# A change to a kernel

A Trainium2 kernel in raw Bass. Each change is traced through the code before it is run; then its result is given, and at the end why.

## The inputs

From the reference program:

~~~python
D_MODEL = 1024
BATCH = 1
SEQ = 1024
DEPTH = 1
LRU_WIDTH = D_MODEL
LRU_BLOCK_W = 256
LRU_BLOCKS = LRU_WIDTH // LRU_BLOCK_W
CONV_W = 4
LRU_C = 8.0
N_HEADS = 8
HEAD_DIM = D_MODEL // N_HEADS
ATTN_WIDTH = N_HEADS * HEAD_DIM
Q_BLOCK = 128
N_GROUPS = 4
EXPERTS_PER_GROUP = 8
N_EXPERTS = N_GROUPS * EXPERTS_PER_GROUP
TOP_K = 2
D_EXPERT = D_MODEL // 2
ROUTE_BLOCK = 128
EPS = 1e-6
IN_WIDTHS = (LRU_WIDTH, LRU_WIDTH, ATTN_WIDTH, ATTN_WIDTH, ATTN_WIDTH, N_HEADS, D_MODEL, D_MODEL)
IN_WIDTH = sum(IN_WIDTHS)
kernel_name = 'hybrid_rglru_fox_hmoe'
_drawn_inputs = setup_inputs
def setup_inputs(seed: int = 0) -> dict:
    key = jax.random.key(seed)
    ks = jax.random.split(key, 23)
    f32 = jnp.float32
    def nrm(k, shape, fan_in):
        return jax.random.normal(k, shape, f32) * (fan_in ** -0.5)
    u = jax.random.uniform(ks[9], (DEPTH, LRU_WIDTH), f32, minval=0.9, maxval=0.999)
    a0 = u ** (1.0 / LRU_C)
    return {
        'x': jax.random.normal(ks[0], (BATCH, SEQ, D_MODEL), f32),
        'g_mix': 1.0 + 0.05 * jax.random.normal(ks[1], (DEPTH, D_MODEL), f32),
        'w_in': nrm(ks[2], (DEPTH, D_MODEL, IN_WIDTH), D_MODEL),
        'conv_w': nrm(ks[3], (DEPTH, CONV_W, LRU_WIDTH), CONV_W),
        'conv_b': 0.02 * jax.random.normal(ks[4], (DEPTH, LRU_WIDTH), f32),
        'w_rg_a': nrm(ks[5], (DEPTH, LRU_BLOCKS, LRU_BLOCK_W, LRU_BLOCK_W), LRU_BLOCK_W),
        'b_rg_a': 0.02 * jax.random.normal(ks[6], (DEPTH, LRU_WIDTH), f32),
        'w_rg_x': nrm(ks[7], (DEPTH, LRU_BLOCKS, LRU_BLOCK_W, LRU_BLOCK_W), LRU_BLOCK_W),
        'b_rg_x': 0.02 * jax.random.normal(ks[8], (DEPTH, LRU_WIDTH), f32),
        'lru_lambda': jnp.log(a0) - jnp.log1p(-a0),
        'b_forget': 2.0 + 0.1 * jax.random.normal(ks[10], (DEPTH, N_HEADS), f32),
        'w_lru_out': nrm(ks[11], (DEPTH, LRU_WIDTH, D_MODEL), LRU_WIDTH),
        'w_attn_out': nrm(ks[12], (DEPTH, ATTN_WIDTH, D_MODEL), ATTN_WIDTH),
        'w_out': nrm(ks[13], (DEPTH, D_MODEL, D_MODEL), D_MODEL),
        'g_ffn': 1.0 + 0.05 * jax.random.normal(ks[14], (DEPTH, D_MODEL), f32),
        'w_route_group': nrm(ks[15], (DEPTH, D_MODEL, N_GROUPS), D_MODEL),
        'b_route_group': 0.01 * jax.random.normal(ks[16], (DEPTH, N_GROUPS), f32),
        'w_route_expert': nrm(ks[17], (DEPTH, D_MODEL, N_EXPERTS), D_MODEL),
        'b_route_expert': 0.01 * jax.random.normal(ks[18], (DEPTH, N_EXPERTS), f32),
        'w_exp_gate': nrm(ks[19], (DEPTH, N_EXPERTS, D_MODEL, D_EXPERT), D_MODEL),
        'w_exp_up': nrm(ks[20], (DEPTH, N_EXPERTS, D_MODEL, D_EXPERT), D_MODEL),
        'w_exp_down': nrm(ks[21], (DEPTH, N_EXPERTS, D_EXPERT, D_MODEL), D_EXPERT),
        'g_final': 1.0 + 0.05 * jax.random.normal(ks[22], (D_MODEL,), f32),
    }
def setup_inputs(seed=0):
    import zlib
    import numpy as np
    out = dict(_drawn_inputs(seed))
    spreads = {}
    factors = {'b_rg_a': 24.215,
     'b_rg_x': 7.984,
     'b_forget': 120.216,
     'b_route_group': 5.589,
     'b_route_expert': 3.73}
    for name, (base, spread) in spreads.items():
        noise = np.random.default_rng([zlib.crc32(name.encode()), seed]).standard_normal(out[name].shape)
        drawn = base * np.exp(spread * noise) if base else spread * noise
        out[name] = jnp.asarray(drawn.astype(out[name].dtype))
    for name, factor in factors.items():
        out[name] = (out[name] * factor).astype(out[name].dtype)
    return out
~~~

## The kernel

This version passes the check below. Parts that the changes do not touch are left out, as marked.

~~~python
import concourse.bass as bass
from concourse import mybir
F32 = mybir.dt.float32
F32R = mybir.dt.float32r
I32 = mybir.dt.int32
U32 = mybir.dt.uint32
ALU = mybir.AluOpType
ACT = mybir.ActivationFunctionType
AX = mybir.AxisListType
P = 128
D = 1024
T = 1024
KD = D // P
NT = T // P
HALF = 512
NH = 8
HD = D // NH
WB = 256
CONV_W = 4
LRU_C = 8.0
EPS = 1e-6
NG = 4
EG = 8
NE = NG * EG
# ... lines 25 to 31 stand in the diff
class Map:
    def __init__(self, nc, start, end):
        self.nc, self.at, self.end = nc, start, end
    def put(self, name, shape, dt=F32):
        size = 4
        for n in shape[1:]:
            size *= n
        place = self.nc.alloc_sbuf_tensor_at(name, shape, dt, offset=self.at)
        self.at += (size + 31) // 32 * 32
        assert self.at <= self.end, (name, self.at, self.end)
        return place
class Steps:
    def __init__(self, engine, sem, start=0):
        self.engine, self.sem, self.start, self.n = engine, sem, start, 0
    def did(self, instruction):
        instruction.then_inc(self.sem, 1)
        self.n += 1
        self.engine.wait_ge(self.sem, self.start + self.n)
class Kernel:
    def __init__(self, nc, ins, out):
# ... lines 52 to 55 left out
        self.qk_d = dram("qk_d", (NH, P, 4, T))
        self.v_d = dram("v_d", (NH // 2, 2, P, NT, WB))
        self.sig_d = dram("sig_d", (2, KD, P, T))
        self.c_d = dram("c_d", (NH, 2, 4, T))
# ... lines 60 to 70 left out
        self.gm = fixed.put("gm", [P, KD])
        self.prm = fixed.put("prm", [P, KD, NPRM])
# ... lines 73 to 87 left out
        self.w_lo = [self.sem(f"w_lo{s}") for s in range(2)]
        self.w_first = [self.sem(f"w_first{s}") for s in range(2)]
        self.w_used = [self.sem(f"w_used{s}") for s in range(2)]
# ... lines 91 to 96 stand in the diff
        return self.stage_sems[-1]
    def stage(self, write, *args):
# ... lines 99 to 102 left out
    def work(self):
        return Map(self.nc, self.work_start, self.high)
    def load_block(self, eng, s, p, src):
        if type(p) is not int or p > 0:
            eng.wait_ge(self.w_used[s], p)
        eng.dma_start(self.w_raw[s][:, :, :], src).then_inc(self.w_loaded[s], 16)
    def split_hi(self, act, s, p):
        act.wait_ge(self.w_loaded[s], 16 * (p + 1))
        act.wait_ge(self.w_used[s], p)
        act.activation(self.w_h[s][:, :, :], self.w_raw[s][:, :, :], ACT.Copy).then_inc(self.w_hi[s], 1)
    def split_lo(self, dve, s, p):
        dve.wait_ge(self.w_hi[s], p + 1)
        dve.tensor_tensor(self.w_l[s][:, :, :], self.w_raw[s][:, :, :], self.w_h[s][:, :, :].bitcast(F32),
                          ALU.subtract).then_inc(self.w_lo[s], 1)
    def w_block(self, w, col):
        return w.rearrange("(k p) n -> p k n", p=P)[:, :, bass.ds(col, WB)]
    def product(self, pe, ps, s, c, chunks_in=None):
        wh, wl = (w[s][:, :, c * P:(c + 1) * P] for w in (self.w_h, self.w_l))
        for k in range(KD):
            if chunks_in is not None:
                pe.wait_ge(chunks_in, k + 1)
            for w, u, first, last in ((wh, self.uh, k == 0, False), (wh, self.ul, False, False),
                                      (wl, self.uh, False, k == KD - 1)):
                for h in range(2):
                    mm = pe.matmul(ps[:, h * HALF:(h + 1) * HALF], w[:, k, :], u[:, k, h * HALF:(h + 1) * HALF],
                                   start=first, stop=last)
        return mm
    def product_rows(self, pe, ps, s, tile, chunks_in=None):
        rows = slice(tile * P, (tile + 1) * P)
# ... lines 132 to 138 left out
    def norm_in(self):
        nc, k_ = self.nc, self
        work = self.work()
# ... lines 142 to 146 left out
        rows = work.put("na_rows", [P, P])
        e, w1, dw, ln, eq = (work.put(f"na_{n}", [P, KD]) for n in ("e", "w1", "dw", "ln", "eq"))
        x_loaded = [self.sem(f"na_x{t}") for t in range(NT)]
        prm_loaded, prm_mm, prm_turned = self.sem("na_prm"), self.sem("na_prm_mm"), self.sem("na_prm_turned")
# ... lines 151 to 153 left out
        sp_exp, sp_one, sp_ln, own = (self.sem(f"na_{n}") for n in ("sp_exp", "sp_one", "sp_ln", "own"))
# ... lines 155 to 158 left out
        turn = k_.ps[3][:, HALF:HALF + P]
        turn_v = turn.rearrange("p (v k) -> p k v", k=KD)
        with nc.Block() as block:
# ... lines 162 to 168 left out
            def _(act):
# ... lines 170 to 183 left out
                for h in range(2):
                    for k in range(KD):
                        act.wait_ge(turned, h * KD + k + 1)
                        act.activation(k_.uh[:, k, h * HALF:(h + 1) * HALF], k_.ps[k % 4][:, 0:HALF], ACT.Copy,
                                       scale=k_.gm[:, k:k + 1]).then_inc(high, 1)
# ... lines 189 to 201 left out
            def _(pe):
                pe.wait_ge(consts, 5)
                pe.wait_ge(prm_loaded, 16 * len(vectors))
                pe.transpose(turn, rows[:, :], k_.ident[:, :]).then_inc(prm_mm, 1)
# ... lines 206 to 214 left out
                        mm.then_inc(turned, 1)
            @block.vector
# ... lines 217 to 224 stand in the diff
                steps.did(dve.tensor_scalar(dw[:, :], w1[:, :], -1.0, None, ALU.add))
                steps.did(dve.tensor_scalar(eq[:, :], dw[:, :], 0.0, None, ALU.is_equal))
                steps.did(dve.tensor_tensor(dw[:, :], dw[:, :], eq[:, :], ALU.add))
                steps.did(dve.reciprocal(dw[:, :], dw[:, :]))
                dve.wait_ge(sp_ln, 1)
                steps.did(dve.tensor_tensor(eq[:, :], eq[:, :], ln[:, :], ALU.add))
# ... lines 231 to 236 stand in the diff
                dve.wait_ge(powered, 1)
                for t in range(NT):
# ... lines 239 to 246 left out
    def lru_qk(self):
        nc, k_ = self.nc, self
        turns = D // WB
        p0, self.pairs = self.pairs, self.pairs + 2 * turns
        work = self.work()
# ... lines 252 to 254 left out
        cur = work.put("lru_prm", [P, 2, NPRM])
        pad = CONV_W - 1
        xr = work.put("lru_xr", [P, 2, T + 8])
        xc = work.put("lru_xc", [P, 2, T])
        xc_h = work.put("lru_xch", [P, 2, T], F32R)
# ... lines 260 to 266 stand in the diff
        SCALE = (1.0, HD ** -0.5)
        sem = self.sem
        rg_loaded, rg_hi, rg_lo = (sem(f"rg_{n}") for n in ("loaded", "hi", "lo"))
# ... lines 270 to 280 stand in the diff
        w_c = (k_.w_first, k_.w_used)
        with nc.Block() as block:
            @block.sync
            def _(sp):
                def gates(i):
                    sp.wait_ge(rg_lo, i)
                    for g, w in enumerate((w_a, w_x)):
                        sp.dma_start(rg_raw[:, g, :, :], w[i]).then_inc(rg_loaded, 16)
# ... lines 289 to 295 stand in the diff
                        k_.load_block(sp, s, p0 + 2 * i + 1, k_.w_block(k_.w_in, col + WB * i))
                    if not last:
                        gates(i + 1)
                    for s, col in enumerate((XR, GR)):
                        store(i, s, 0)
                        k_.load_block(sp, s, p0 + 2 * i + 2, k_.w_block(k_.w_in, VC + WB * s if last else col + WB + WB * i))
                        store(i, s, 1)
                gates(0)
# ... lines 304 to 311 stand in the diff
                pool.memset(zeros[:, :], 0.0).then_inc(cleared, 1)
                pool.wait_ge(cleared, 1)
                with pool.Fori(0, MAXX) as j:
                    pool.dma_start(k_.y_d[bass.ds(NE * BLK + BLK * j, BLK), :].rearrange("p (a n) -> p a n", n=P),
                                   zeros[:, :].unsqueeze(1).to_broadcast([P, D // P, P])).then_inc(filled, 16)
                pool.wait_ge(filled, 16 * MAXX)
            @block.tensor
            def _(pe):
                def products(i, s, pair, read, count):
                    pe.wait_ge(k_.w_lo[s], p0 + 2 * i + pair + 1)
                    for c in range(2):
                        pe.wait_ge(read[c], count)
                        k_.product(pe, k_.ps[c], s, c).then_inc(w_c[c][s], 1)
# ... lines 325 to 343 left out
            def _(act):
                def xr_copy(i, c):
                    act.wait_ge(w_c[c][0], p0 + 2 * i + 1)
                    act.activation(xr[:, c, pad:pad + T], k_.ps[c][:, :], ACT.Copy).then_inc(xr_out[c], 1)
# ... lines 348 to 353 left out
                def qk_high(i, g, c):
                    act.wait_ge(w_c[c][g], p0 + 2 * i + 2)
                    act.wait_ge(qk_stored[c], 16 * (2 * i + g))
                    act.activation(st[c][:, 0, :], k_.ps[c][:, :], ACT.Copy, scale=SCALE[g]).then_inc(qk_hi[g][c], 1)
                with act.Fori(0, turns) as i:
                    k_.split_hi(act, 1, p0 + 2 * i)
                    act.wait_ge(mixed, 2 * i)
# ... lines 361 to 367 left out
                    conv_high(i, 1)
                    for c in range(2):
# ... lines 370 to 385 stand in the diff
                    k_.split_hi(act, 0, p0 + 2 * i + 2)
                    for c in range(2):
# ... lines 388 to 394 stand in the diff
                                             in1=st[c][:, 0, :].bitcast(F32), op0=ALU.mult,
                                             op1=ALU.subtract).then_inc(qk_lo[g][c], 1)
# ... lines 397 to 403 stand in the diff
                        dve.wait_ge(xr_out[c], i + 1)
                        w = lambda j: cur[:, c, PW + j:PW + j + 1]
# ... lines 406 to 417 left out
                        else:
                            k_.split_lo(dve, 0, p0 + 2 * i + 1)
# ... lines 420 to 438 stand in the diff
                    for c in range(2):
                        qk_low(i, 1, c)
                    assert steps.n == PER
    def value(self):
        nc, k_ = self.nc, self
        n_pairs = D // WB // 2
        p0, self.pairs = self.pairs, self.pairs + n_pairs
        work = self.work()
# ... lines 447 to 453 stand in the diff
            def _(sp):
                def store(i, s):
                    for t in range(4):
                        sp.wait_ge(lo[t], 4 * i + 2 * s + 2)
                    for part in range(2):
                        sp.dma_start(k_.v_d[2 * i + s, part], st[s][part][:, :, :].bitcast(F32)).then_inc(stored[s], 16)
                with sp.Fori(0, n_pairs - 1) as i:
                    for s in range(2):
                        k_.load_block(sp, s, p0 + i + 1, k_.w_block(k_.w_in, VC + WB * (2 + s) + 2 * WB * i))
                        store(i, s)
# ... lines 464 to 471 stand in the diff
                    for s, t in steps_of_slot:
                        if t == 0:
                            pe.wait_ge(k_.w_lo[s], p0 + i + 1)
                        pe.wait_ge(lo[t % 4], 4 * i + 2 * s + t // 4)
                        mm = k_.product_rows(pe, k_.ps[t % 4][:, 0:WB], s, t)
                        mm.then_inc(k_.w_first[s] if t == 0 else k_.w_used[s] if t == NT - 1 else v_mm[s], 1)
            @block.scalar
            def _(act):
                with act.Fori(0, n_pairs) as i:
                    for s, t in steps_of_slot:
                        if t == 0:
                            act.wait_ge(stored[s], 32 * i)
                        if t in (0, NT - 1):
                            act.wait_ge((k_.w_first if t == 0 else k_.w_used)[s], p0 + i + 1)
                        else:
                            act.wait_ge(v_mm[s], (NT - 2) * i + t)
                        act.activation(st[s][0][:, t, :], k_.ps[t % 4][:, 0:WB], ACT.Copy).then_inc(hi[t % 4], 1)
# ... lines 489 to 493 left out
            def _(dve):
                with dve.Fori(0, n_pairs) as i:
                    for s, t in steps_of_slot:
                        dve.wait_ge(hi[t % 4], 4 * i + 2 * s + t // 4 + 1)
                        dve.tensor_tensor(st[s][1][:, t, :], k_.ps[t % 4][:, 0:WB],
                                          st[s][0][:, t, :].bitcast(F32), ALU.subtract).then_inc(lo[t % 4], 1)
# ... lines 500 to 503 left out
    def merge_gates(self):
        nc, k_ = self.nc, self
        n_pairs = D // WB
        p0, self.pairs = self.pairs, self.pairs + n_pairs
        work = self.work()
        st = [[work.put(f"m_{s}{c}", [P, T]) for c in range(2)] for s in range(2)]
        f_raw = work.put("f_raw", [P, KD, NH])
        f_h = work.put("f_h", [P, KD, NH], F32R)
        f_l = work.put("f_l", [P, KD, NH], F32R)
        b_f = work.put("b_f", [NH, 1])
# ... lines 514 to 529 stand in the diff
                def store(i, s):
                    for c in range(2):
                        sp.wait_ge(out[s][c], i + 1)
                        sp.dma_start(k_.sig_d[s, 2 * i + c], st[s][c][:, :]).then_inc(stored[s][c], 16)
# ... lines 534 to 537 left out
                sp.wait_ge(ones_set, 1)
                for part, row in ((0, 0), (0, 1), (1, 2), (1, 3)):
                    sp.dma_start(k_.c_d[:, part, row, :], ones[:, :]).then_inc(rows_stored, 16)
                sp.wait_ge(c_hi, 2)
                sp.wait_ge(c_lo, 2)
                for part, row, src in ((0, 2, c_h), (0, 3, c_l), (1, 0, n_h), (1, 1, n_l)):
                    sp.dma_start(k_.c_d[:, part, row, :], src[:, :].bitcast(F32)).then_inc(rows_stored, 16)
# ... lines 545 to 559 stand in the diff
                        for h in range(2):
                            mm = pe.matmul(k_.ps[3][0:NH, h * HALF:(h + 1) * HALF], w[:, k, :],
# ... lines 562 to 578 stand in the diff
                act.activation(eq[:, :], w1[:, :], ACT.Ln).then_inc(d_ln, 1)
# ... lines 580 to 601 stand in the diff
                dve.scalar_tensor_tensor(out=e[:, :], in0=f[:, :], scalar=-1.0, in1=f[:, :], op0=ALU.mult, op1=ALU.max)\
                    .then_inc(sized, 1)
                dve.wait_ge(sized, 3)
                steps.did(dve.tensor_scalar(f[:, :], f[:, :], 0.0, None, ALU.min))
                dve.wait_ge(d_exp, 1)
                dve.tensor_scalar(w1[:, :], e[:, :], 1.0, None, ALU.add).then_inc(one, 1)
                dve.wait_ge(one, 1)
                steps.did(dve.tensor_scalar(dw[:, :], w1[:, :], -1.0, None, ALU.add))
                dve.wait_ge(d_ln, 1)
# ... lines 611 to 617 left out
                dve.wait_ge(ones_set, 1)
                steps.did(dve.tensor_tensor_scan(c_sum[:, :], ones[:, :], f[:, :], 0.0, ALU.mult, ALU.add))
                assert steps.n == PER
# ... lines 621 to 627 stand in the diff
    def branch_out(self, branch):
        nc, k_ = self.nc, self
        n_pairs = D // WB // 2
        p0, self.pairs = self.pairs, self.pairs + n_pairs
# ... lines 632 to 637 stand in the diff
        named = lambda what: [[self.sem(f"{tag}_{what}{s}{c}") for c in range(2)] for s in range(2)]
        loaded, gated = named("loaded"), named("gated")
        in_loaded = [self.sem(f"{tag}_in{r}") for r in range(4)]
        in_hi, in_lo, own = (self.sem(f"{tag}_{n}") for n in ("hi", "split", "own"))
        both = [(s, c) for s in range(2) for c in range(2)]
        source = lambda k: k_.mix[:, k, :] if branch == 0 else stage[k % 4][:, :]
# ... lines 644 to 650 stand in the diff
                        sp.dma_start(stage[k % 4][:, :], k_.o_d[k]).then_inc(in_loaded[k % 4], 16)
                def gates(i):
                    for s, c in both:
                        sp.wait_ge(gated[s][c], i)
                        sp.dma_start(sg[s][c][:, :], k_.sig_d[branch, 4 * i + 2 * s + c]).then_inc(loaded[s][c], 16)
                with sp.Fori(0, n_pairs - 1) as i:
                    gates(i)
# ... lines 658 to 663 stand in the diff
            def _(pe):
                with pe.Fori(0, n_pairs) as i:
                    for s, c in both:
                        if c == 0:
                            pe.wait_ge(k_.w_lo[s], p0 + i + 1)
                        pe.wait_ge(gated[s][c], i)
                        k_.product(pe, k_.ps[2 * s + c], s, c, in_lo if (s, c) == (0, 0) else None).then_inc((k_.w_first, k_.w_used)[c][s], 1)
# ... lines 671 to 680 left out
            def _(dve):
# ... lines 682 to 685 left out
                with dve.Fori(0, n_pairs) as i:
                    k_.split_lo(dve, 1, p0 + i)
                    for s, c in both:
                        dve.wait_ge((k_.w_first, k_.w_used)[c][s], p0 + i + 1)
# ... lines 690 to 694 left out
                        else:
                            dve.tensor_tensor(sg[s][c][:, :], k_.ps[2 * s + c][:, :], sg[s][c][:, :], ALU.mult)\
                                .then_inc(own, 1)
                            dve.wait_ge(own, 4 * i + 2 * s + c + 1)
# ... lines 699 to 720 stand in the diff
        parts = [(n, kb, min(4, n % NT + 1 - kb)) for n in range(tiles) for kb in range(0, n % NT + 1, 4)]
        of_tile = [[st for st, part in enumerate(parts) if part[0] == n] for n in range(tiles)]
# ... lines 723 to 730 left out
        def steps(engine, step):
# ... lines 732 to 738 left out
        def later(engine, semaphore, count):
            if type(count) is not int or count > 0:
                engine.wait_ge(semaphore, count)
        with nc.Block() as block:
# ... lines 743 to 764 stand in the diff
                        store(i, c)
# ... lines 766 to 773 stand in the diff
                pool.wait_ge(masks, 1)
                pool.affine_select(out=mask[:, T - P:T], in_=mask[:, T - P:T], compare_op=ALU.is_ge, fill=NEG, base=0,
                                   pattern=[[-1, P]], channel_multiplier=1).then_inc(masks, 1)
            @block.tensor
            def _(pe):
                def scores(i, n):
                    c, qb = n // NT, n % NT
                    keys = (qb + 1) * P
                    if qb == 0:
                        pe.wait_ge(qk_in[c], 16 * (i + 1))
                        pe.wait_ge(c_in[c], 16 * (i + 1))
# ... lines 785 to 793 left out
                    mm.then_inc(s_mm, 1)
                def turn(i, n):
                    pe.wait_ge(scaled, tiles * i + n + 1)
                    for st in of_tile[n]:
                        _, kb, m = parts[st]
                        later(pe, lo, len(parts) * i + st - 1)
                        for j in range(m):
                            mm = pe.transpose(turned(st)[:, j * P:(j + 1) * P],
                                              sb[n % SB][:, (kb + j) * P:(kb + j + 1) * P], k_.ident[:, :])
                        mm.then_inc(t_mm, 1)
# ... lines 804 to 826 left out
            def _(act):
# ... lines 828 to 833 left out
                def exponent(i, n):
                    keys = (n % NT + 1) * P
                    act.wait_ge(negated, tiles * i + n + 1)
                    act.activation(sb[n % SB][:, 0:keys], sb[n % SB][:, 0:keys], ACT.Exp,
                                   bias=small[:, n % 2, 1:2], accum_out=small[:, n % 2, 2:3]).then_inc(exped, 1)
# ... lines 839 to 882 left out
    def project(self):
        nc, k_ = self.nc, self
        n_pairs = D // WB // 2
        p0, self.pairs = self.pairs, self.pairs + n_pairs
        work = self.work()
# ... lines 888 to 897 left out
        with nc.Block() as block:
# ... lines 899 to 927 left out
            def _(dve):
# ... lines 929 to 934 left out
                def turn(i, last):
                    for s in range(2):
                        for t in range(NT):
                            if t in (0, NT - 1):
                                dve.wait_ge((k_.w_first if t == 0 else k_.w_used)[s], p0 + i + 1)
                            else:
                                dve.wait_ge(mm_done[s], (NT - 2) * i + t)
                            part = k_.x2[:, t, bass.ds(WB * (2 * i + s), WB)]
                            dve.tensor_tensor(part, part, k_.ps[t % 4][:, 0:WB], ALU.add).then_inc(added[t % 4], 1)
                            if (s, t) == (0, 1):
                                k_.split_lo(dve, 1, p0 + i)
                        if s == 0 and not last:
                            k_.split_lo(dve, 0, p0 + i + 1)
                turn(0, False)
                turn(1, True)
    def route(self):
        nc, k_, ins = self.nc, self, self.ins
# ... lines 952 to 954 left out
        work = Map(nc, self.raw_end, self.work_start)
        put, sem = work.put, self.sem
# ... lines 957 to 965 left out
        m_exp, eq, oh1, oh2, prod = (put(f"rt_{n}", [P, NT, NE]) for n in ("mexp", "eq", "oh1", "oh2", "prod"))
# ... lines 967 to 971 left out
        limit, over = put("rt_limit", [P, NE, KD - 1]), put("rt_over", [P, NE, KD - 1])
        jj, before, which = put("rt_jj", [1, NX, NE]), put("rt_before", [1, NX, NE]), put("rt_which", [1, NX])
        in_sem, zeroed, filled, consts = sem("rt_in"), sem("rt_zeroed"), sem("rt_filled"), sem("rt_consts")
        averaged, powered, scaled, stored = (
            sem(f"rt_{n}") for n in ("averaged", "powered", "scaled", "stored0"))
        stored = [stored, sem("rt_stored1")]
        turned, copied, logit_mm, logit_out = (sem(f"rt_{n}") for n in ("turned", "copied", "mm", "logit"))
        own, to_exp, exped, chosen, rank_mm, dest_out, scattered = (
            sem(f"rt_{n}") for n in ("own", "to_exp", "exped", "chosen", "rank", "dest", "scattered"))
        tiles = NT // 2
        with nc.Block() as block:
            @block.sync
            def _(sp):
# ... lines 985 to 987 left out
                rows = lambda w: w[0].rearrange("(k p) n -> p k n", p=P)
# ... lines 989 to 1062 left out
            def _(dve):
# ... lines 1064 to 1080 left out
                steps = Steps(dve, own)
# ... lines 1082 to 1139 left out
    def load_piece(self, eng, piece, kind, half, e, first=False):
# ... lines 1141 to 1169 left out
        nc, k_ = self.nc, self
        work, high = Map(nc, self.raw_end, self.work_start), Map(nc, self.x2_end, self.high)
        k_.e_h = [work.put(f"e_h{s}", [P, 4, HALF], F32R) for s in range(3)]
        k_.e_l = [work.put(f"e_l{s}", [P, 4, HALF], F32R) for s in range(3)]
# ... lines 1174 to 1182 left out
        sem = self.sem
# ... lines 1184 to 1402 left out
    def combine(self):
        nc, k_ = self.nc, self
        work = Map(nc, self.fixed_end, self.work_start)
# ... lines 1406 to 1410 left out
        sem = self.sem
# ... lines 1412 to 1414 left out
        stored = [sem(f"cb_stored{b}") for b in range(2)]
        with nc.Block() as block:
            @block.gpsimd
            def _(pool):
                pool.memset(power[:, :], -0.5).then_inc(const, 1)
                pool.wait_ge(const, 1)
                def root(t):
# ... lines 1422 to 1492 left out
~~~

## The check

Each version is built for the chip and then run in the instruction-level simulator with its race detector on. The run must end, and the outputs must be finite and agree with the reference within bounds. A version can fail by a data race, a semaphore race, a deadlock, NaN or inf, wrong values, a read of memory that it has not written, or a refusal by the build. The simulator fills memory that was never written with NaN and refuses most reads of bytes that still belong to an earlier tile.

## Change 1, to the kernel above

~~~diff
--- before.py
+++ after.py
@@ -25,7 +25,7 @@
 FE = 512
 XR, GR, QC, KC, VC, FL, ML, MA = 0, D, 2 * D, 3 * D, 4 * D, 5 * D, 5 * D + NH, 6 * D + NH
 NEG = -3.0e38
-PW, PB, PBA, PBX, PS, NPRM = 0, 4, 5, 6, 7, 8
+PW, PB, PBA, PBX, PS, PN, NPRM = 0, 4, 5, 6, 7, 8, 9
 BLK = 128
 MAXX = 2 * T // BLK
 SLOTS = (NE + MAXX) * BLK
@@ -91,6 +91,11 @@
         self.pairs = 0
         self.e_in = [self.sem(f"e_in{r}") for r in range(6)]
         self.e_hi, self.e_lo, self.e_used = ([self.sem(f"e_{n}{s}") for s in range(3)] for n in ("hi", "lo", "used"))
+        stores = lambda name: [self.sem(f"{name}_stored{c}") for c in range(2)]
+        self.qk_stored, self.v_stored, self.o_stored = stores("qk"), stores("v"), stores("o")
+        self.sig_stored = [stores(f"sig{s}") for s in range(2)]
+        self.rows_stored = self.sem("c_stored")
+        self.qk_in, self.v_in, self.c_in = ([self.sem(f"at_{n}_in{c}") for c in range(2)] for n in ("qk", "v", "c"))
         self.ps = [nc.alloc_psum_tensor(f"ps{t}", [P, 2 * HALF], F32) for t in range(4)]
     def sem(self, name):
         self.stage_sems.append(self.nc.alloc_semaphore(name))
@@ -217,8 +222,8 @@
             def _(dve):
                 steps = Steps(dve, own)
                 dve.wait_ge(prm_mm, 1)
-                dve.tensor_copy(k_.prm[:, :, :], turn_v[:, :, 0:NPRM]).then_inc(prm_turned, 1)
-                dve.tensor_copy(k_.gm[:, :], turn[:, NPRM * KD:(NPRM + 1) * KD]).then_inc(prm_turned, 1)
+                dve.tensor_copy(k_.prm[:, :, 0:PN], turn_v[:, :, 0:PN]).then_inc(prm_turned, 1)
+                dve.tensor_copy(k_.gm[:, :], turn[:, PN * KD:(PN + 1) * KD]).then_inc(prm_turned, 1)
                 dve.wait_ge(sp_exp, 1)
                 dve.tensor_scalar(w1[:, :], e[:, :], 1.0, None, ALU.add).then_inc(sp_one, 1)
                 dve.wait_ge(sp_one, 1)
@@ -231,6 +236,7 @@
                 steps.did(dve.tensor_tensor(eq[:, :], eq[:, :], dw[:, :], ALU.mult))
                 steps.did(dve.tensor_tensor(eq[:, :], eq[:, :], e[:, :], ALU.mult))
                 dve.tensor_scalar(k_.prm[:, :, PS], eq[:, :], LRU_C / 2, None, ALU.mult).then_inc(own, 1)
+                dve.tensor_scalar(k_.prm[:, :, PN], eq[:, :], -LRU_C, None, ALU.mult).then_inc(own, 1)
                 dve.wait_ge(squared, NT)
                 dve.tensor_scalar(mean[:, :], total[:, :], 1.0 / D, EPS, ALU.mult, ALU.add).then_inc(averaged, 1)
                 k_.split_lo(dve, 0, 0)
@@ -260,7 +266,7 @@
         xc_l = work.put("lru_xcl", [P, 2, T], F32R)
         root_at = work.at - 2 * (2 * T * 4)
         rt_sb = Map(nc, root_at, work.at).put("lru_rt", [P, 2, T])
-        t_sb = work.put("lru_t", [P, 2, T])
+        a_sb = work.put("lru_a", [P, 2, T])
         i_sb = xr[:, :, pad:pad + T]
         gl = work.put("lru_gl", [P, 2, T])
         st = [work.put(f"qk_{c}", [P, 2, T], F32R) for c in range(2)]
@@ -270,11 +276,11 @@
         xr_out = [sem(f"lru_xr_out{c}") for c in range(2)]
         gr_out = [sem(f"lru_gr_out{c}") for c in range(2)]
         qk_hi, qk_lo = ([[sem(f"qk_{n}{g}{c}") for c in range(2)] for g in range(2)] for n in ("hi", "lo"))
-        qk_stored = [sem(f"qk_stored{c}") for c in range(2)]
+        qk_stored = k_.qk_stored
         conv, xch_done, xcl_done = (sem(f"lru_{n}") for n in ("conv", "xch", "xcl"))
         gate_mm = [sem(f"lru_gate_mm{g}") for g in range(2)]
         gate_out = [sem(f"lru_gate_out{g}") for g in range(2)]
-        t_done, root, mixed, own = (sem(f"lru_{n}") for n in ("t", "root", "mixed", "own"))
+        t_done, a_done, root, mixed, own = (sem(f"lru_{n}") for n in ("t", "a", "root", "mixed", "own"))
         w_a, w_x = (self.ins[n][0].rearrange("b (c p) n -> b p c n", p=P) for n in ("w_rg_a", "w_rg_x"))
         zeroed, cleared, filled = sem("lru_zeroed"), sem("lru_cleared"), sem("lru_filled")
         zeros = self.zeros
@@ -289,7 +295,8 @@
                 def store(i, g, c):
                     sp.wait_ge(qk_lo[g][c], i + 1)
                     part = 2 - 2 * g
-                    sp.dma_start(k_.qk_d[2 * i + c][:, part:part + 2, :], st[c][:, :, :].bitcast(F32))\
+                    head = 2 * i + c if g == 0 else i + i + c
+                    sp.dma_start(k_.qk_d[head][:, part:part + 2, :], st[c][:, :, :].bitcast(F32))\
                         .then_inc(qk_stored[c], 16)
                 def turn(i, last):
                     for s, col in enumerate((KC, QC)):
@@ -304,8 +311,6 @@
                 with sp.Fori(0, turns - 1) as i:
                     turn(i, False)
                 turn(turns - 1, True)
-                for c in range(2):
-                    sp.wait_ge(qk_stored[c], 32 * turns)
             @block.gpsimd
             def _(pool):
                 pool.memset(xr[:, :, 0:pad], 0.0).then_inc(zeroed, 1)
@@ -370,16 +375,20 @@
                         gelu(i, c)
                     for m in range(2):
                         act.wait_ge(gate_mm[0], 2 * i + m + 1)
-                        act.activation(t_sb[:, m, :], k_.ps[2][:, :], ACT.Sigmoid, bias=cur[:, m, PBA:PBA + 1])\
+                        act.activation(a_sb[:, m, :], k_.ps[2][:, :], ACT.Sigmoid, bias=cur[:, m, PBA:PBA + 1])\
                             .then_inc(gate_out[0], 1)
                         act.wait_ge(gate_mm[1], 2 * i + m + 1)
                         act.activation(i_sb[:, m, :], k_.ps[3][:, :], ACT.Sigmoid, bias=cur[:, m, PBX:PBX + 1])\
                             .then_inc(gate_out[1], 1)
+                    for m in range(2):
                         act.wait_ge(gate_out[0], 2 * i + m + 1)
-                        act.activation(t_sb[:, m, :], t_sb[:, m, :], ACT.Tanh, scale=cur[:, m, PS:PS + 1])\
+                        act.activation(rt_sb[:, m, :], a_sb[:, m, :], ACT.Tanh, scale=cur[:, m, PS:PS + 1])\
                             .then_inc(t_done, 1)
-                    act.wait_ge(t_done, 2 * i + 2)
-                    act.activation(rt_sb[:, :, :], t_sb[:, :, :], ACT.Sqrt).then_inc(root, 1)
+                    for m in range(2):
+                        act.wait_ge(t_done, 2 * i + m + 1)
+                        act.activation(a_sb[:, m, :], a_sb[:, m, :], ACT.Exp, scale=cur[:, m, PN:PN + 1])\
+                            .then_inc(a_done, 1)
+                    act.activation(rt_sb[:, :, :], rt_sb[:, :, :], ACT.Sqrt).then_inc(root, 1)
                     k_.split_hi(act, 1, p0 + 2 * i + 1)
                     for c in range(2):
                         qk_high(i, 0, c)
@@ -388,7 +397,7 @@
                         qk_high(i, 1, c)
             @block.vector
             def _(dve):
-                PER = 21
+                PER = 15
                 def qk_low(i, g, c):
                     dve.wait_ge(qk_hi[g][c], i + 1)
                     dve.scalar_tensor_tensor(out=st[c][:, 1, :], in0=k_.ps[c][:, :], scalar=SCALE[g],
@@ -397,7 +406,7 @@
                 dve.wait_ge(zeroed, 1)
                 with dve.Fori(0, turns) as i:
                     steps = Steps(dve, own, i * PER)
-                    dve.wait_ge(t_done, 2 * i)
+                    dve.wait_ge(a_done, 2 * i)
                     steps.did(dve.tensor_scalar(cur[:, :, :], k_.prm[:, bass.ds(2 * i, 2), :], 1.0, None, ALU.mult))
                     k_.split_lo(dve, 1, p0 + 2 * i)
                     for c in range(2):
@@ -420,19 +429,17 @@
                         dve.wait_ge(xch_done, 2 * i + c + 1)
                         dve.tensor_tensor(xc_l[:, c, :], xc[:, c, :], xc_h[:, c, :].bitcast(F32),
                                           ALU.subtract).then_inc(xcl_done, 1)
+                    dve.wait_ge(a_done, 2 * i + 2)
                     dve.wait_ge(root, i + 1)
                     k_.split_lo(dve, 1, p0 + 2 * i + 1)
                     for m in range(2):
-                        t = t_sb[:, m, :]
+                        a = a_sb[:, m, :]
                         rt = rt_sb[:, m, :]
-                        steps.did(dve.tensor_scalar(t, t, 1.0, None, ALU.add))
-                        steps.did(dve.reciprocal(t, t))
                         steps.did(dve.tensor_tensor(i_sb[:, m, :], i_sb[:, m, :], xc[:, m, :], ALU.mult))
                         qk_low(i, 0, m)
-                        steps.did(dve.scalar_tensor_tensor(out=rt, in0=rt, scalar=2.0, in1=t, op0=ALU.mult, op1=ALU.mult))
+                        steps.did(dve.scalar_tensor_tensor(out=rt, in0=a, scalar=1.0, in1=rt, op0=ALU.add, op1=ALU.mult))
                         steps.did(dve.tensor_tensor(i_sb[:, m, :], i_sb[:, m, :], rt, ALU.mult))
-                        steps.did(dve.tensor_scalar(t, t, 2.0, -1.0, ALU.mult, ALU.add))
-                        steps.did(dve.tensor_tensor_scan(rt, t, i_sb[:, m, :], 0.0, ALU.mult, ALU.add))
+                        steps.did(dve.tensor_tensor_scan(rt, a, i_sb[:, m, :], 0.0, ALU.mult, ALU.add))
                         dve.tensor_tensor(k_.mix[:, bass.ds(2 * i + m, 1), :].rearrange("p a t -> p (a t)"),
                                           rt, gl[:, m, :], ALU.mult).then_inc(mixed, 1)
                     k_.split_lo(dve, 0, p0 + 2 * i + 2)
@@ -447,7 +454,7 @@
         st = [[work.put(f"v_{s}{part}", [P, NT, WB], F32R) for part in range(2)] for s in range(2)]
         v_mm = [self.sem(f"v_mm{s}") for s in range(2)]
         hi, lo = ([self.sem(f"v_{n}{t}") for t in range(4)] for n in ("hi", "lo"))
-        stored = [self.sem(f"v_stored{s}") for s in range(2)]
+        stored = k_.v_stored
         steps_of_slot = [(s, t) for s in range(2) for t in range(NT)]
         with nc.Block() as block:
             @block.sync
@@ -464,8 +471,6 @@
                 for s, col in enumerate((ML, MA)):
                     k_.load_block(sp, s, p0 + n_pairs, k_.w_block(k_.w_in, col))
                     store(n_pairs - 1, s)
-                for s in range(2):
-                    sp.wait_ge(stored[s], 32 * n_pairs)
             @block.tensor
             def _(pe):
                 with pe.Fori(0, n_pairs) as i:
@@ -514,16 +519,19 @@
         f, e, w1, dw, eq, ones = (work.put(f"d_{n}", [NH, T]) for n in ("f", "e", "w1", "dw", "eq", "ones"))
         c_h, c_l, n_h, n_l = (work.put(f"d_{n}", [NH, T], F32R) for n in ("ch", "cl", "nh", "nl"))
         named = lambda what: [[self.sem(f"m_{what}{s}{c}") for c in range(2)] for s in range(2)]
-        out, stored = named("out"), named("stored")
-        f_loaded, f_hi, f_lo, f_mm, sized, d_exp, one, d_ln, own, ones_set, c_hi, c_lo, rows_stored = (
+        out, stored = named("out"), k_.sig_stored
+        f_loaded, f_hi, f_lo, f_mm, sized, d_exp, one, d_ln, own, ones_set, c_hi, c_lo = (
             self.sem(f"d_{n}") for n in ("loaded", "hi", "lo", "mm", "sized", "exp", "one", "ln", "own", "ones",
-                                         "c_hi", "c_lo", "stored"))
+                                         "c_hi", "c_lo"))
+        rows_stored = k_.rows_stored
         both = [(s, c) for s in range(2) for c in range(2)]
         c_sum = dw
         PER = 10
         with nc.Block() as block:
             @block.sync
             def _(sp):
+                for c in range(2):
+                    sp.wait_ge(k_.v_stored[c], 16 * NH // 2)
                 sp.dma_start(f_raw[:, :, :], k_.w_in.rearrange("(k p) n -> p k n", p=P)[:, :, FL:FL + NH])\
                     .then_inc(f_loaded, 16)
                 sp.dma_start(b_f[:, :], k_.ins["b_forget"].rearrange("a h -> h a")).then_inc(f_loaded, 16)
@@ -545,15 +553,24 @@
                 for s in range(2):
                     k_.load_block(sp, s, p0 + n_pairs, k_.w_block(k_.ins["w_lru_out"][0], WB * s))
                     store(n_pairs - 1, s)
-                sp.wait_ge(rows_stored, 16 * 8)
-                for s, c in both:
-                    sp.wait_ge(stored[s][c], 16 * n_pairs)
             @block.gpsimd
             def _(pool):
+                pool.wait_ge(f_loaded, 32)
                 pool.memset(ones[:, :], 1.0).then_inc(ones_set, 1)
             @block.tensor
             def _(pe):
+                def turn(i):
+                    for s, c in both:
+                        if c == 0:
+                            pe.wait_ge(k_.w_lo[s], p0 + i + 1)
+                        pe.wait_ge(out[s][c], i)
+                        k_.product(pe, k_.ps[2 * s + c], s, c).then_inc((k_.w_first, k_.w_used)[c][s], 1)
+                for s, c in both:
+                    if c == 0:
+                        pe.wait_ge(k_.w_lo[s], p0 + 1)
+                    k_.product(pe, k_.ps[2 * s + c], s, c).then_inc((k_.w_first, k_.w_used)[c][s], 1)
                 pe.wait_ge(f_lo, 1)
+                pe.wait_ge(out[1][1], 1)
                 for k in range(KD):
                     for w, u, first, last in ((f_h, k_.uh, k == 0, False), (f_h, k_.ul, False, False),
                                               (f_l, k_.uh, False, k == KD - 1)):
@@ -562,17 +579,22 @@
                                            u[:, k, h * HALF:(h + 1) * HALF], start=first, stop=last)
                 mm.then_inc(f_mm, 1)
                 pe.wait_ge(sized, 2)
-                with pe.Fori(0, n_pairs) as i:
-                    for s, c in both:
-                        if c == 0:
-                            pe.wait_ge(k_.w_lo[s], p0 + i + 1)
-                        pe.wait_ge(out[s][c], i)
-                        k_.product(pe, k_.ps[2 * s + c], s, c).then_inc((k_.w_first, k_.w_used)[c][s], 1)
+                with pe.Fori(1, n_pairs) as i:
+                    turn(i)
             @block.scalar
             def _(act):
+                k_.split_hi(act, 1, p0)
                 act.wait_ge(f_loaded, 32)
                 act.activation(f_h[:, :, :], f_raw[:, :, :], ACT.Copy).then_inc(f_hi, 1)
-                k_.split_hi(act, 1, p0)
+                def turn(i, last):
+                    for s, c in both:
+                        act.wait_ge((k_.w_first, k_.w_used)[c][s], p0 + i + 1)
+                        if type(i) is not int or i > 0:
+                            act.wait_ge(stored[s][c], 16 * i)
+                        act.activation(st[s][c][:, :], k_.ps[2 * s + c][:, :], ACT.Sigmoid).then_inc(out[s][c], 1)
+                        if c == 1 and not (last and s == 1):
+                            k_.split_hi(act, s, p0 + i + 1)
+                turn(0, False)
                 act.wait_ge(sized, 3)
                 act.activation(e[:, :], e[:, :], ACT.Exp, scale=-1.0).then_inc(d_exp, 1)
                 act.wait_ge(one, 1)
@@ -580,22 +602,17 @@
                 act.wait_ge(own, PER)
                 act.activation(c_h[:, :], c_sum[:, :], ACT.Copy).then_inc(c_hi, 1)
                 act.activation(n_h[:, :], c_sum[:, :], ACT.Copy, scale=-1.0).then_inc(c_hi, 1)
-                def turn(i, last):
-                    for s, c in both:
-                        act.wait_ge((k_.w_first, k_.w_used)[c][s], p0 + i + 1)
-                        act.wait_ge(stored[s][c], 16 * i)
-                        act.activation(st[s][c][:, :], k_.ps[2 * s + c][:, :], ACT.Sigmoid).then_inc(out[s][c], 1)
-                        if c == 1 and not (last and s == 1):
-                            k_.split_hi(act, s, p0 + i + 1)
-                with act.Fori(0, n_pairs - 1) as i:
+                with act.Fori(1, n_pairs - 1) as i:
                     turn(i, False)
                 turn(n_pairs - 1, True)
             @block.vector
             def _(dve):
                 steps = Steps(dve, own)
+                k_.split_lo(dve, 1, p0)
                 dve.wait_ge(f_hi, 1)
                 dve.tensor_tensor(f_l[:, :, :], f_raw[:, :, :], f_h[:, :, :].bitcast(F32), ALU.subtract).then_inc(f_lo, 1)
-                k_.split_lo(dve, 1, p0)
+                for s in range(2):
+                    k_.split_lo(dve, s, p0 + 1)
                 dve.wait_ge(f_mm, 1)
                 dve.tensor_scalar(f[:, :], k_.ps[3][0:NH, :], b_f[:, :], None, ALU.add).then_inc(sized, 2)
                 dve.wait_ge(sized, 2)
@@ -621,7 +638,7 @@
                 dve.wait_ge(c_hi, 2)
                 dve.tensor_tensor(c_l[:, :], c_sum[:, :], c_h[:, :].bitcast(F32), ALU.subtract).then_inc(c_lo, 1)
                 dve.tensor_tensor(n_l[:, :], c_h[:, :].bitcast(F32), c_sum[:, :], ALU.subtract).then_inc(c_lo, 1)
-                with dve.Fori(0, n_pairs - 1) as i:
+                with dve.Fori(1, n_pairs - 1) as i:
                     for s in range(2):
                         k_.split_lo(dve, s, p0 + i + 1)
                 k_.split_lo(dve, 0, p0 + n_pairs)
@@ -632,6 +649,8 @@
         weights = self.ins["w_lru_out" if branch == 0 else "w_attn_out"][0]
         following = self.ins["w_attn_out" if branch == 0 else "w_out"][0]
         work = self.work()
+        if branch == 0:
+            self.attention_inputs()
         tag = "lo" if branch == 0 else "ao"
         sg = [[work.put(f"{tag}_sg{s}{c}", [P, T]) for c in range(2)] for s in range(2)]
         stage = [work.put(f"{tag}_in{r}", [P, T]) for r in range(4)]
@@ -644,7 +663,12 @@
         with nc.Block() as block:
             @block.sync
             def _(sp):
-                if branch == 1:
+                if branch == 0:
+                    for s, c in both:
+                        sp.wait_ge(k_.sig_stored[s][c], 16 * (D // WB))
+                else:
+                    for g in range(2):
+                        sp.wait_ge(k_.o_stored[g], 16 * NH)
                     for k in range(KD):
                         if k >= 4:
                             sp.wait_ge(in_lo, k - 3)
@@ -658,6 +682,15 @@
                     for s in range(2):
                         k_.load_block(sp, s, p0 + i + 1, k_.w_block(weights, WB * (2 + s) + 2 * WB * i))
                 gates(n_pairs - 1)
+                if branch == 0:
+                    for c in range(2):
+                        sp.wait_ge(k_.qk_stored[c], 16 * NH)
+                        sp.wait_ge(k_.v_stored[c], 16 * NH // 2)
+                    sp.wait_ge(k_.rows_stored, 16 * 8)
+                    for c in range(2):
+                        if c == 0:
+                            k_.load_head_qk(sp, 0, c)
+                        k_.load_head_v(sp, 0, c)
                 for s in range(2):
                     k_.load_block(sp, s, p0 + n_pairs, k_.w_block(following, WB * s))
             @block.tensor
@@ -699,22 +732,34 @@
                             dve.tensor_tensor(mix, mix, sg[s][c][:, :], ALU.add).then_inc(gated[s][c], 1)
                         if (s, c) == (0, 1):
                             k_.split_lo(dve, 0, p0 + i + 1)
+    def attention_inputs(self):
+        work = self.work()
+        at_qk1 = work.put("at_qk1", [P, 4, T], F32R)
+        self.at_qk = [work.put("at_qk0", [P, 4, T], F32R), at_qk1]
+        self.at_v = [work.put(f"at_v{c}", [P, 2, NT, HD], F32R) for c in range(2)]
+        self.at_rows = [work.put(f"at_rows{c}", [4, 2, T], F32R) for c in range(2)]
+        self.at_work = work
+    def load_head_qk(self, eng, i, c):
+        eng.dma_start(self.at_qk[c][:, :, :].bitcast(F32), self.qk_d[2 * i + c]).then_inc(self.qk_in[c], 16)
+        eng.dma_start(self.at_rows[c][:, :, :].bitcast(F32), self.c_d[2 * i + c].rearrange("a r t -> r a t"))\
+            .then_inc(self.c_in[c], 16)
+    def load_head_v(self, eng, i, c):
+        for part in range(2):
+            eng.dma_start(self.at_v[c][:, part, :, :].bitcast(F32),
+                          self.v_d[i, part, :, :, c * HD:(c + 1) * HD]).then_inc(self.v_in[c], 16)
     def attention(self):
         nc, k_ = self.nc, self
         upper = Map(nc, self.act_start, self.work_start - 4 * KD * T)
-        qk = [upper.put(f"at_qk{c}", [P, 4, T], F32R) for c in range(2)]
-        v = [upper.put(f"at_v{c}", [P, 2, NT, HD], F32R) for c in range(2)]
-        o_sb = [upper.put(f"at_o{g}", [P, HALF]) for g in range(2)]
-        mask = upper.put("at_mask", [P, T])
-        work = self.work()
-        rows = [work.put(f"at_rows{c}", [4, 2, T], F32R) for c in range(2)]
-        pt_h = [work.put(f"at_pth{g}", [P, 4 + 4 * g, HALF], F32R) for g in range(2)]
-        pt_l = [work.put(f"at_ptl{g}", [P, 4 + 4 * g, HALF], F32R) for g in range(2)]
+        qk, v, rows, work = k_.at_qk, k_.at_v, k_.at_rows, k_.at_work
+        o_sb = [work.put(f"at_o{g}", [P, HALF]) for g in range(2)]
+        mask = work.put("at_mask", [P, T])
+        pt_h = [upper.put(f"at_pth{g}", [P, 4 + 4 * g, HALF], F32R) for g in range(2)]
+        pt_l = [upper.put(f"at_ptl{g}", [P, 4 + 4 * g, HALF], F32R) for g in range(2)]
         SB = 4
-        sb = [(work if b < 2 else upper).put(f"at_s{b}", [P, T]) for b in range(SB)]
+        sb = [upper.put(f"at_s{b}", [P, T]) for b in range(SB)]
         small = work.put("at_small", [P, 2, 4])
         sem = self.sem
-        qk_in, v_in, c_in, stored = ([sem(f"at_{n}{c}") for c in range(2)] for n in ("qk", "vin", "cin", "stored"))
+        qk_in, v_in, c_in, stored = k_.qk_in, k_.v_in, k_.c_in, k_.o_stored
         names = ("mask", "s_mm", "maxed", "negated", "exped", "inverted", "scaled", "t_mm", "hi", "lo", "pv_mm", "o_out")
         masks, s_mm, maxed, negated, exped, inverted, scaled, t_mm, hi, lo, pv_mm, o_out = (sem("at_" + n) for n in names)
         turns, tiles = NH // 2, 2 * NT
@@ -743,22 +788,16 @@
             @block.sync
             def _(sp):
                 def load_qk(i, c):
-                    later(sp, s_mm, tiles * i - tiles + NT * (c + 1))
-                    sp.dma_start(qk[c][:, :, :].bitcast(F32), k_.qk_d[2 * i + c]).then_inc(qk_in[c], 16)
-                    sp.dma_start(rows[c][:, :, :].bitcast(F32), k_.c_d[2 * i + c].rearrange("a r t -> r a t"))\
-                        .then_inc(c_in[c], 16)
+                    sp.wait_ge(s_mm, tiles * i - tiles + NT * (c + 1))
+                    k_.load_head_qk(sp, i, c)
                 def load_v(i, c):
-                    later(sp, pv_mm, 4 * i - 2 + 2 * c)
-                    for part in range(2):
-                        sp.dma_start(v[c][:, part, :, :].bitcast(F32),
-                                     k_.v_d[i, part, :, :, c * HD:(c + 1) * HD]).then_inc(v_in[c], 16)
+                    sp.wait_ge(pv_mm, 4 * i - 2 + 2 * c)
+                    k_.load_head_v(sp, i, c)
                 def store(i, c):
                     for g in range(2):
                         sp.wait_ge(o_out, 4 * i + 2 * c + g + 1)
                         sp.dma_start(k_.o_d[2 * i + c][:, g * HALF:(g + 1) * HALF], o_sb[g][:, :]).then_inc(stored[g], 16)
-                for c in range(2):
-                    load_qk(0, c)
-                    load_v(0, c)
+                k_.load_head_qk(sp, 0, 1)
                 with sp.Fori(0, turns - 1) as i:
                     for c in range(2):
                         load_qk(i + 1, c)
@@ -766,8 +805,6 @@
                         load_v(i + 1, c)
                 for c in range(2):
                     store(turns - 1, c)
-                for g in range(2):
-                    sp.wait_ge(stored[g], 32 * turns)
             @block.gpsimd
             def _(pool):
                 pool.memset(mask[:, :], 0.0).then_inc(masks, 1)
~~~

### Trace

1. The hunks in order.
 - Constants: `PN = 8`, `NPRM = 9`, so `prm` and `cur` gain a column.
 - `__init__`: 17 semaphores (`qk`, `v`, `o`, `sig`, `c` stores; `qk`, `v`, `c` loads).
 - `norm_in`: the copy of `prm` stops at `PN`, `gm` comes from column `PN * KD`, and a new write goes to `prm[:, :, PN]`.
 - `lru_qk`: `t_sb` becomes `a_sb`, Tanh writes `rt_sb`, Exp is added with `a_done`, `PER` goes 21 to 15, `head` has two forms, and the closing waits on `qk_stored` go.
 - `value`: closing waits go.
 - `merge_gates`: a `v_stored` wait opens it, pair 0 runs before the forget product on `ps[3]`, loops start at 1, and closing waits go.
 - `branch_out`: new waits, and head 0 loads and head 1's v loads for attention.
 - New `attention_inputs`, `load_head_qk`, `load_head_v`.
 - `attention`: the map is swapped between `upper` and `work`, the first loads move, and the final waits go.

2. Parameters. Old `NPRM * KD` was 64, and new `PN * KD` is 64, so `gm` reads the same columns. `turn_v[:, :, 0:PN]` is the same eight vectors. Column 8 is written from `eq` by `dve`, after the `steps.did` that completed `eq`, before any stage that reads it. The extra `own` increment follows the counted steps, and the preceding `PS` write already increments outside `steps`. The lines that fill `rows` are left out.

3. Is the new recurrence the same function? Let s be the softplus value in `eq` and r the sigmoid. Old t = tanh(4sr), and 2/(1+t) - 1 = exp(-8sr). The new Exp has scale `-LRU_C` times s: equal. The old input factor was 2·sqrt(t)/(1+t). The new one is (a + 1)·sqrt(t), and 1 + a = 2/(1+t): equal. The operand order `in0=a, scalar=1.0, op0=ALU.add, in1=rt, op1=ALU.mult` gives this.

4. Does Tanh into `rt_sb` destroy live data? `root_at` is `work.at - 16384`, so `rt_sb` lies on `xc_h`, which the gate matmuls read. The first `m` loop waits `gate_mm[0]` and `gate_mm[1]` up to 2i + 2, and only the second loop writes `rt_sb`. Both blocks' matmuls are complete. The split of the loop closes this. The previous turn's `dve` reads are held by `act.wait_ge(mixed, 2 * i)`.

5. ACT chain. Exp in place on `a_sb[:, m]` waits `t_done` 2i + m + 1, so Tanh has read it. Sqrt follows the wait for 2i + 2, which covers both halves of `rt_sb`. `dve` waits `a_done` 2i + 2 and `root` i + 1. `cur` is rewritten after `a_done >= 2i`, and Exp is the last reader of `cur` in a turn. For i = 0, 1 and 3 the values are 0, 2 and 6.
 `steps`: seven per `m` became four, so the total loses 6: 21 - 6 = 15.

6. `head`: for g = 1, `i + i + c` equals `2 * i + c`. Each `qk_stored[c]` gets two stores in each of four turns, 128 in all.

7. Which bytes are under unfinished qk stores? `lru_qk` places cur 96, xr 8256, xc, xc_h and xc_l 24576, a 8192 and gl 8192, which is 49312 before `st`, plus the three unprinted lines. `value` uses 4 × 8192 = 32768 from `work_start`: clear of it. `merge_gates` uses 16384 + 768 + 32 + 24576 + 16384 = 58144. Does that reach `st`? The three lines before `cur` should hold the gate weights: `rg_raw` is [P, 2, 2, 256], 4096 bytes, and with its high and low parts 12288. Then `st` starts at 61600. It is clear if so; the placement itself is not printed.

8. v stores. `merge_gates` overlays them from offset 0. Each `v_stored[c]` gets 32 per pair over two pairs, 64, and `16 * NH // 2` is 64. Only `sp` waits. Are the others held? `f_loaded` comes from DMAs issued after that wait. `act` waits for 32 before `f_h` and before turn 0's sigmoid into `st`. `pool` now waits for it before `ones`. `dve` writes `f_l` after `f_hi`, and its other work buffers after `f_mm`. All are held.

9. Does the reordering of `merge_gates` deadlock? PE needs `w_lo[0] >= p0 + 1`, whose split belongs to the previous stage, and `w_lo[1]`, which `act` and `dve` do first. The four products of pair 0 raise `w_used[0]` and `w_used[1]` to p0 + 1. `act` runs the four sigmoids and splits p0 + 1 in both slots; its loads need `w_used` at p0 + 1. `dve` gives `f_lo` before it waits in `split_lo(dve, s, p0 + 1)`, so PE passes `f_lo`. It passes `out[1][1] >= 1` after the last sigmoid, issues the forget product, and `dve` takes `f_mm` to `sized` 2. PE then runs pairs 1 to 3. `sp` serves its store loop before the `ones_set` and `c_hi` waits, and neither of those needs the last block. No cycle appears.
 Bank: `ps[3]` is rewritten after sigmoid (1,1), and pair 1 rewrites it only after `sized >= 2`. Closed.
 Middle and last: `act` runs i = 1, 2, then 3, with stored waits 16, 32, 48. `dve` runs i = 1, 2 to p0 + 3, then slot 0 at p0 + 4. The counts match the old ones, since p0 + 1 moved to the front.

10. `branch_out(0)`. The sig waits are 16 × 4 = 64, one store per pair on each semaphore. `sg` at 0 to 16384 is loaded only after those waits. `at_qk1` lies at 0 to 16384, `at_qk0` at 16384 to 32768, `at_v` to 49152, `at_rows` to 65536. The preload fills `at_qk0`, rows 0 and both `at_v`. `stage` shares `at_qk0`, but `source` takes `k_.mix` for branch 0. Could the preload meet unfinished stores? `qk_stored` 128, `v_stored` 64 and `rows_stored` 128 are waited first on the same issuing engine. These waits also make the DRAM reads ordered; the Trainium skill's DMA page says the full completion count means the data landed, while a shared queue gives no such order.

11. Attention. `at_qk1`, over `sg`, is loaded only in this stage by `k_.load_head_qk(sp, 0, 1)`, when branch 0's `dve` reads are over. PE waits `qk_in[c]` and `c_in[c]` at 16(i + 1), and each head adds 16. Refill waits for i + 1 = 1: `s_mm` 8 and 16, `pv_mm` 2 and 4, as before.
 Space: `upper` holds 49152 + 16384 = 65536, against the old 32768 + 16384 + 4096 + 4096 + 8192 = 65536. `work` holds 65536 + 4096 + 4096 + 32 = 73760, against the old 16384 + 49152 + 8192 + 32 = 73760. Both are unchanged. `prm` and `cur` add 32 bytes each; the stage totals cannot be formed.

12. After attention. `o_stored[g]` gets eight stores, 128, equal to `16 * NH`. `branch_out(1)` waits on them before reading `o_d`. `o_sb` lies at 65536 and above, away from `sg` and `stage`.

13. Do the moved semaphores survive a stage's end? The lines of `stage` are left out. `w_used` and its kin are made in `__init__` and count across stages through `pairs`; the new ones are made beside them.

14. Weighing. No fault was met. The riskiest new access is the preload of `at_qk0` and rows inside `branch_out(0)`, closed by `sp.wait_ge(k_.qk_stored[c], 16 * NH)` and `sp.wait_ge(k_.rows_stored, 16 * 8)`. What remains open is the unprinted placement before `cur`, the `rows` fill, and the semaphore and byte budgets. The forecast is a pass.

Verdict before the run: it passes the check (chance of passing: 80 in 100).

### Result

The version passed the check.

## Why change 1 passed

A near version failed with a data race:

~~~text
RaceCondition: Single-core race (core 0)
WRITE(b_f_1833) without proper synchronization with prior op READ(v_10_1200) that updates v_stored1 to 48, but this WRITE only waited on v_stored1 >= 32. Both are SDMA packets (numbered per (queue, engine) ring, over the whole run, in the order their producers registered them): prior is packets on HWDGE queue of SP (qSPDynamicHW) engines 0,1,2,3,4,5,6,7,8,9,10,11,12,13,14,15 (#60 on engine 0); current is packets on HWDGE queue of SP (qSPDynamicHW) engines 0,1,2,3,4,5,6,7 (#63 on engine 0): the two DMAs spray these bytes over their engines differently (or the simulator does not know which engin [cut]
[cut]
~~~

From that version to this one:

~~~diff
--- before.py
+++ after.py
@@ -296,5 +296,6 @@
                     sp.wait_ge(qk_lo[g][c], i + 1)
                     part = 2 - 2 * g
-                    sp.dma_start(k_.qk_d[2 * i + c][:, part:part + 2, :], st[c][:, :, :].bitcast(F32))\
+                    head = 2 * i + c if g == 0 else i + i + c
+                    sp.dma_start(k_.qk_d[head][:, part:part + 2, :], st[c][:, :, :].bitcast(F32))\
                         .then_inc(qk_stored[c], 16)
                 def turn(i, last):
@@ -530,4 +531,6 @@
             @block.sync
             def _(sp):
+                for c in range(2):
+                    sp.wait_ge(k_.v_stored[c], 16 * NH // 2)
                 sp.dma_start(f_raw[:, :, :], k_.w_in.rearrange("(k p) n -> p k n", p=P)[:, :, FL:FL + NH])\
                     .then_inc(f_loaded, 16)
@@ -553,4 +556,5 @@
             @block.gpsimd
             def _(pool):
+                pool.wait_ge(f_loaded, 32)
                 pool.memset(ones[:, :], 1.0).then_inc(ones_set, 1)
             @block.tensor
@@ -580,4 +584,5 @@
             @block.scalar
             def _(act):
+                k_.split_hi(act, 1, p0)
                 act.wait_ge(f_loaded, 32)
                 act.activation(f_h[:, :, :], f_raw[:, :, :], ACT.Copy).then_inc(f_hi, 1)
@@ -590,5 +595,4 @@
                         if c == 1 and not (last and s == 1):
                             k_.split_hi(act, s, p0 + i + 1)
-                k_.split_hi(act, 1, p0)
                 turn(0, False)
                 act.wait_ge(sized, 3)
@@ -605,7 +609,7 @@
             def _(dve):
                 steps = Steps(dve, own)
+                k_.split_lo(dve, 1, p0)
                 dve.wait_ge(f_hi, 1)
                 dve.tensor_tensor(f_l[:, :, :], f_raw[:, :, :], f_h[:, :, :].bitcast(F32), ALU.subtract).then_inc(f_lo, 1)
-                k_.split_lo(dve, 1, p0)
                 for s in range(2):
                     k_.split_lo(dve, s, p0 + 1)
~~~

The easiest place to break was the start of `merge_gates`, once `value` no longer waited for its own stores. `v_10` occupies bytes 16384 to 24576 of the work area. The four `m_` tiles end at 16384 and `f_raw`, `f_h` and `f_l` take 256 bytes each, so `b_f` starts at 17152, inside `v_10`.

The line that holds it is `sp.wait_ge(k_.v_stored[c], 16 * NH // 2)`, which is 64: two pairs of two stores of 16. The other engines that write over the v tiles follow, through `f_loaded`, `f_hi` or `f_mm`.

The near version lacks this wait. Its message names the write of `b_f` against the store reading `v_10`, the one that brings `v_stored1` to 48, with only 32 waited. That 32 is likely `act.wait_ge(stored[s], 32 * i)` at i = 1. The other hunks do not order this pair. `ones` starts at 37664, beyond the v tiles' end at 32768, so the added Pool wait is not what cures it.

The message adds that both DMAs sit on SP's queue but spray the bytes differently: the store runs on engines 0 to 15 and the write of `b_f` on engines 0 to 7. The deciding rule is on the DMA skill page: nothing orders DMAs across the engines, so where two DMAs spray the shared bytes over different engines, as here, sharing a queue is no substitute for a wait; the full completion count shows that the earlier one is done.

On a chip. No chip run of this version is shown, and a pass in the simulator leaves that open.

The trace in hindsight. The forecast was right. Step 8 decided it: it found the overlay, recounted 64, and followed every engine's first write back to the `sp` wait. The byte sums recount as written: 49312, 58144, 65536 and 73760. Step 7 rested on a guess for the unprinted tiles before `cur` ("should hold the gate weights"). Step 9 rested partly on the left-out store loop in `sp`, and step 13 on the left-out lines of `stage`. The pass settles, for the simulator, the doubts about qk-store placement, the `rows` fill, the semaphore lifetime and the space and semaphore budgets.

To carry over. When the waits on a stage's closing stores are moved to a later stage, add up the byte offsets of the later stage's first tiles and check that each write over a tile still being stored follows a wait for the full count, DMA loads on the same queue included where they spray the bytes over their engines differently from the store.
